# A change to a kernel

A Trainium2 kernel in Tile. Each change is traced through the code before it is run; then its result is given, and at the end why.

## The inputs

From the reference program:

~~~python
D_MODEL = 1024
BATCH = 1
SEQ = 4096
DEPTH = 1
A_DK = 128
A_DV = 128
A_HEADS = D_MODEL // (2 * A_DV)
CONV_K = 4
B_DK = 128
B_DV = 128
B_HEADS = D_MODEL // (2 * B_DV)
ROPE_BASE = 10000.0
CHUNK = 64
N_GROUPS = 8
EXPERTS_PER_GROUP = 8
N_EXPERTS = N_GROUPS * EXPERTS_PER_GROUP
TOP_K = 2
D_EXPERT = 256
EPS = 1e-6
A_QK = A_HEADS * A_DK
A_V = A_HEADS * A_DV
A_CONV = 2 * A_QK + A_V
B_QK = B_HEADS * B_DK
B_V = B_HEADS * B_DV
D_MIX = A_V + B_V
IN_SIZES = (A_QK, A_QK, A_V, A_V, A_HEADS, A_HEADS, B_QK, B_QK, B_V, B_V)
D_IN = sum(IN_SIZES)
kernel_name = "hybrid_deltanet_retention_hmoe"
_drawn_inputs = setup_inputs
def setup_inputs(seed: int = 0) -> dict:
    key = jax.random.key(seed)
    ks = jax.random.split(key, 20)
    f32 = jnp.float32
    def nrm(k, shape, scale):
        return jax.random.normal(k, shape, f32) * scale
    def gain(k, shape):
        return 1.0 + 0.02 * jax.random.normal(k, shape, f32)
    x = nrm(ks[0], (BATCH, SEQ, D_MODEL), 1.0)
    attn_norm = gain(ks[1], (DEPTH, D_MODEL))
    w_in = nrm(ks[2], (DEPTH, D_MODEL, D_IN), D_MODEL ** -0.5)
    conv_a = nrm(ks[3], (DEPTH, CONV_K, A_CONV), CONV_K ** -0.5)
    a_log = jnp.log(jax.random.uniform(ks[4], (DEPTH, A_HEADS), f32, 1.0, 16.0))
    dt = jnp.exp(jax.random.uniform(ks[5], (DEPTH, A_HEADS), f32, math.log(1e-3), math.log(1e-1)))
    dt_bias = dt + jnp.log(-jnp.expm1(-dt))
    norm_a = gain(ks[6], (DEPTH, A_DV))
    norm_b = gain(ks[7], (DEPTH, B_V))
    w_out = nrm(ks[8], (DEPTH, D_MIX, D_MODEL), D_MIX ** -0.5)
    ffn_norm = gain(ks[9], (DEPTH, D_MODEL))
    w_router_group = nrm(ks[10], (DEPTH, D_MODEL, N_GROUPS), D_MODEL ** -0.5)
    w_router_expert = nrm(ks[11], (DEPTH, D_MODEL, N_EXPERTS), D_MODEL ** -0.5)
    w_gate = nrm(ks[12], (DEPTH, N_EXPERTS, D_MODEL, D_EXPERT), D_MODEL ** -0.5)
    w_up = nrm(ks[13], (DEPTH, N_EXPERTS, D_MODEL, D_EXPERT), D_MODEL ** -0.5)
    w_down = nrm(ks[14], (DEPTH, N_EXPERTS, D_EXPERT, D_MODEL), D_EXPERT ** -0.5)
    final_norm = gain(ks[15], (D_MODEL,))
    return {"x": x, "attn_norm": attn_norm, "w_in": w_in, "conv_a": conv_a,
            "a_log": a_log, "dt_bias": dt_bias, "norm_a": norm_a, "norm_b": norm_b,
            "w_out": w_out, "ffn_norm": ffn_norm, "w_router_group": w_router_group,
            "w_router_expert": w_router_expert, "w_gate": w_gate, "w_up": w_up,
            "w_down": w_down, "final_norm": final_norm}
def setup_inputs(seed=0):
    import zlib
    import numpy as np
    out = dict(_drawn_inputs(seed))
    spreads = {}
    factors = {'norm_a': 14.963, 'norm_b': 15.061, 'final_norm': 8.196, 'ffn_norm': 5.98}
    for name, (base, spread) in spreads.items():
        noise = np.random.default_rng([zlib.crc32(name.encode()), seed]).standard_normal(out[name].shape)
        drawn = base * np.exp(spread * noise) if base else spread * noise
        out[name] = jnp.asarray(drawn.astype(out[name].dtype))
    for name, factor in factors.items():
        out[name] = (out[name] * factor).astype(out[name].dtype)
    return out
~~~

## The kernel

This version passes the check below. Parts that the changes do not touch are left out, as marked.

~~~python
import math
from contextlib import ExitStack
import numpy as np
import concourse.bass as bass
import concourse.tile as tile
from concourse import mybir
F32 = mybir.dt.float32
F32R = mybir.dt.float32r
BF = mybir.dt.bfloat16
I32 = mybir.dt.int32
AF = mybir.ActivationFunctionType
OP = mybir.AluOpType
PSUM = bass.MemoryType.PSUM
DRAM = bass.MemoryType.DRAM
P = 128
D = 1024
KC = D // P
T = 512
NT = T // P
EPS = 1e-6
HA = 4
DK = 128
GA, BA = 1536, 2048
QB, KB, VB, GB = 2056, 2568, 3080, 3592
NEXP, NGRP, EPG, DE = 64, 8, 8, 256
LEVELS = (1, 2, 4, 8, 16, 32, 64)
C_ID, C_UT, C_ONE, C_NEG = 0, 128, 256, 384
C_LV = 512
C_CV = C_LV + 128 * len(LEVELS)
C_EF = C_CV + 4
C_CB = C_EF + 4
C_N = C_CB + 512
def constants(S):
    i = np.arange(P)
    J, I = np.meshgrid(i, i, indexing="ij")
# ... lines 36 to 53 left out
    return c.astype(np.float32), rope
def rows(ap, off, pat):
    return bass.AP(tensor=ap.tensor, offset=ap.offset + off, ap=pat)
def mixer(tc, x, attn_norm, w_in, conv_a, a_log, dt_bias, norm_a, norm_b, cst, rope, mixed):
    nc = tc.nc
    S = x.shape[-2]
    DIN = w_in.shape[-1]
    with ExitStack() as ctx:
        cp = ctx.enter_context(tc.tile_pool(name="c", bufs=1))
        wp = ctx.enter_context(tc.tile_pool(name="w", bufs=2))
        xp = ctx.enter_context(tc.tile_pool(name="x", bufs=2))
        hp = ctx.enter_context(tc.tile_pool(name="h", bufs=1))
        gp = ctx.enter_context(tc.tile_pool(name="g", bufs=2))
        sp = ctx.enter_context(tc.tile_pool(name="s", bufs=2))
        pacc = ctx.enter_context(tc.tile_pool(name="pa", bufs=2, space=PSUM))
        ptr = ctx.enter_context(tc.tile_pool(name="pt", bufs=2, space=PSUM))
        psm = ctx.enter_context(tc.tile_pool(name="ps", bufs=4, space=PSUM))
        C = cp.tile([P, C_N], F32, name="cst")
# ... lines 72 to 76 left out
        prow = cp.tile([56, P], F32, name="prow")
        nc.sync.dma_start(prow[:48], rows(conv_a, 0, [[P, 48], [1, P]]))
        nc.sync.dma_start(prow[48:56], rows(attn_norm, 0, [[P, 8], [1, P]]))
        pcol = cp.tile([P, 56], F32, name="pcol")
        pp = ptr.tile([P, 512], F32, name="tr")
        nc.tensor.transpose(pp[:, :56], prow, ident[:56, :56])
        nc.vector.tensor_copy(pcol, pp[:, :56])
        nrow = cp.tile([P, 128 + 512 + 8], F32, name="nrow")
# ... lines 85 to 89 left out
        nega = cp.tile([P, 4], F32, name="nega")
# ... lines 91 to 93 left out
        ex = cp.tile([P, 16], F32, name="ex")
        nc.gpsimd.memset(ex[:, 0:8], -0.5)
        nc.gpsimd.memset(ex[:, 8:16], 0.5)
        halo = cp.tile([P, 12, 3], F32, name="halo")
        nc.gpsimd.memset(halo, 0.0)
        Sa = cp.tile([P, 4, P], F32, name="Sa")
        nc.gpsimd.memset(Sa, 0.0)
        Sb = cp.tile([P, 4, P], F32, name="Sb")
        nc.gpsimd.memset(Sb, 0.0)
        hh = hp.tile([P, KC, T], F32R, name="hh")
        hl = hp.tile([P, KC, T], F32R, name="hl")
        def load_w(c0, n):
            wh = wp.tile([P, KC, 264], F32R, name="wh")
            wl = wp.tile([P, KC, 264], F32R, name="wl")
            for k in range(KC):
                if k % 4 == 0:
                    raw = wp.tile([P, 4, 264], F32, name="wraw")
                    nc.sync.dma_start(raw[:, :, :n], rows(w_in, c0 + k * P * DIN, [[DIN, P], [P * DIN, 4], [1, n]]))
                sc = pcol[:, 48 + k:49 + k]
                nc.scalar.activation(wh[:, k, :n], raw[:, k % 4, :n], AF.Copy, scale=sc)
                nc.vector.scalar_tensor_tensor(wl[:, k, :n], raw[:, k % 4, :n], sc, wh[:, k, :n].bitcast(F32),
                                               op0=OP.mult, op1=OP.subtract)
            return wh, wl
        def proj_t(w, cc):
            wh, wl = w
            a = pacc.tile([P, T], F32, name="acc")
            for k in range(KC):
                s = slice(cc * P, cc * P + P)
                nc.tensor.matmul(a, wh[:, k, s], hh[:, k, :], start=(k == 0), stop=False)
                nc.tensor.matmul(a, wh[:, k, s], hl[:, k, :], start=False, stop=False)
                nc.tensor.matmul(a, wl[:, k, s], hh[:, k, :], start=False, stop=(k == KC - 1))
            return a
        def proj_n(w, tt, n):
            wh, wl = w
            a = pacc.tile([P, T], F32, name="acc")
            for k in range(KC):
                s = slice(tt * P, tt * P + P)
                nc.tensor.matmul(a[:, :n], hh[:, k, s], wh[:, k, :n], start=(k == 0), stop=False)
                nc.tensor.matmul(a[:, :n], hh[:, k, s], wl[:, k, :n], start=False, stop=False)
                nc.tensor.matmul(a[:, :n], hl[:, k, s], wh[:, k, :n], start=False, stop=(k == KC - 1))
            return a
        def silu_gate(a, nrm, n):
            th = gp.tile([P, 256], F32, name="th", bufs=1)
            nc.scalar.activation(th, a[:, :256], AF.Tanh, scale=0.5)
            gs = gp.tile([P, 256], F32, name="gs", bufs=8)
            nc.vector.scalar_tensor_tensor(gs, th, 1.0, a[:, :256], op0=OP.add, op1=OP.mult)
            nc.gpsimd.tensor_mul(gs.rearrange("p (a b) -> p a b", a=n), gs.rearrange("p (a b) -> p a b", a=n), nrm)
            return gs
        def norm_out(po, e, gs, t0, col):
            ss = sp.tile([P, 2], F32, name="ss", bufs=4)
            jk = sp.tile([P, P], BF, name="jk", bufs=2)
            for i in range(2):
                nc.scalar.activation(jk, po[:, i], AF.Square, accum_out=ss[:, i:i + 1])
            nc.vector.scalar_tensor_tensor(ss, ss, 1.0 / P, e, op0=OP.mult, op1=OP.add)
            nc.gpsimd.tensor_tensor(ss, ss, ex[:, 0:2], op=OP.pow)
            m = sp.tile([P, 2, P], F32, name="mx", bufs=3)
            for i in range(2):
                nc.vector.scalar_tensor_tensor(m[:, i], po[:, i], ss[:, i:i + 1], gs[:, i * P:i * P + P],
                                               op0=OP.mult, op1=OP.mult)
            nc.sync.dma_start(mixed[t0:t0 + P, col:col + 256], m.rearrange("p a b -> p (a b)"))
        for sb in range(S // T):
            t0 = sb * T
            st = sp.tile([P, 8], F32, name="st")
            for i in range(NT):
                xi = xp.tile([P, D], F32, name="xi", bufs=2)
                nc.sync.dma_start(xi, rows(x, (t0 + i * P) * D, [[D, P], [1, D]]))
                jx = gp.tile([P, D], BF, name="cv", bufs=1)
# ... lines 161 to 164 left out
                for q in range(2):
                    tr = ptr.tile([P, 4, P], F32, name="tr")
# ... lines 167 to 172 left out
            for pr in (1, 0):
# ... lines 174 to 176 left out
                if pr:
                    ba = gp.tile([P, NT, 8], F32, name="ba")
# ... lines 179 to 183 left out
                if pr:
                    co = gp.tile([P, 14, 16], F32, name="co")
                    v = lambda i: co[:, i]
                    v3 = lambda i: co[:, i].rearrange("p (a b) -> p a b", a=4)
                    BETA, GC, NEGC, EGC, DEC, ELAST = range(6)
                    TMP = 6
# ... lines 190 to 210 left out
                    pg = psm.tile([P, 512], F32, name="sm")
# ... lines 212 to 219 left out
                for wi, c0 in ((0, 0), (1, 512), (2, 1024)):
                    w = load_w(c0 + 256 * pr, 256)
                    if wi == 0:
                        qk = gp.tile([P, 2, 2, T], F32, name="qk")
                    elif wi == 2:
                        vt = gp.tile([P, 2, T], F32, name="vt", bufs=1)
                    for cc in range(2):
                        ch = wi * 4 + 2 * pr + cc
                        a = proj_t(w, cc)
                        xin = gp.tile([P, T + 3], F32, name="xin", bufs=2)
# ... lines 230 to 233 left out
                        cv = gp.tile([P, T], F32, name="cv", bufs=1)
# ... lines 235 to 242 left out
def gdn_pair(tc, sb, pr, co, gs, qkv, vt, L):
    nc = tc.nc
    sp, gp, ptr, psm, ex, Sa = L["sp"], L["gp"], L["ptr"], L["psm"], L["ex"], L["Sa"]
    ident, neg, C, norm_out = L["ident"], L["neg"], L["C"], L["norm_out"]
    BETA, GC, NEGC, EGC, DEC, ELAST = range(6)
# ... lines 248 to 250 left out
    tk = gp.tile([P, 6, 8], F32, name="tk")
    SSK, SSQ, RKI, BK, VS, EQ = range(6)
    kd = gp.tile([P, 2, NT, P], F32, name="kd", bufs=1)
    vr = gp.tile([P, 2, NT, P], F32, name="vr", bufs=1)
    jk = sp.tile([P, P], BF, name="jk", bufs=2)
    for i, h in enumerate(hs):
        tr = ptr.tile([P, NT, P], F32, name="tr")
# ... lines 258 to 262 left out
        tr = ptr.tile([P, NT, P], F32, name="tr")
# ... lines 264 to 276 left out
    at, qd, am = [], [], []
    for i, h in enumerate(hs):
        tr = ptr.tile([P, NT, P], F32, name="tr")
# ... lines 280 to 283 left out
        tr = ptr.tile([P, NT, P], F32, name="tr")
        for c in range(NT):
            nc.tensor.transpose(tr[:, c], col(GC, c, h).to_broadcast([P, P]), ident)
        E = gp.tile([P, NT, P], F32, name="E", bufs=1)
# ... lines 288 to 290 left out
        q = gp.tile([P, NT, P], F32, name="qd")
        nc.scalar.activation(q, tr, AF.Exp)
        nc.vector.tensor_tensor(q.rearrange("p a b -> p (a b)"), q.rearrange("p a b -> p (a b)"), qkv[:, i, 0], op=OP.mult)
        a_ = gp.tile([P, NT, P], F32, name="at")
        m_ = gp.tile([P, NT, P], F32, name="am")
        for c2 in range(2):
            g = psm.tile([P, 2, 256], F32, name="sm")
# ... lines 298 to 308 left out
    X, U = [None, None], [None, None]
    idb = ident[:, None, :].to_broadcast([P, NT, P])
    for li, m in enumerate(LEVELS):
        lv = C[:, C_LV + li * P:C_LV + li * P + P][:, None, :].to_broadcast([P, NT, P])
        mts = []
        for i in range(2):
            mt = gp.tile([P, NT, P], F32, name="mt", bufs=2)
            nc.gpsimd.tensor_tensor(mt, at[i], lv, op=OP.mult)
            mts.append(mt)
        for i in range(2):
            if m == 1:
                u = gp.tile([P, NT, P], F32, name="U")
                nc.vector.tensor_tensor(u, idb, mts[i], op=OP.subtract)
                tr = ptr.tile([P, NT, P], F32, name="tr")
                for c in range(NT):
                    nc.tensor.transpose(tr[:, c], u[:, c], ident)
                xx = gp.tile([P, NT, P], F32, name="X")
# ... lines 326 to 328 left out
            w = psm.tile([P, NT, P], F32, name="sm")
            for c in range(NT):
                nc.tensor.matmul(w[:, c], mts[i][:, c], X[i][:, c], start=True, stop=True)
            ws = gp.tile([P, NT, P], F32, name="ws")
            nc.scalar.activation(ws, w, AF.Copy)
            if m < 64:
                px = psm.tile([P, NT, P], F32, name="sm")
# ... lines 336 to 338 left out
            pu = psm.tile([P, NT, P], F32, name="sm")
# ... lines 340 to 342 left out
    for c in range(NT):
        cs = slice(c * P, c * P + P)
        pk = psm.tile([P, 2, P], F32, name="sm")
        for i, h in enumerate(hs):
            nc.tensor.matmul(pk[:, i], qkv[:, i, 1, cs], Sa[:, h], start=True, stop=True)
        r = sp.tile([P, 2, P], F32, name="r")
        for i, h in enumerate(hs):
            nc.vector.scalar_tensor_tensor(r[:, i], pk[:, i], col(NEGC, c, h), vr[:, i, c], op0=OP.mult, op1=OP.add)
        pz = psm.tile([P, 2, P], F32, name="sm")
        for i, h in enumerate(hs):
            nc.tensor.matmul(pz[:, i], U[i][:, c], r[:, i], start=True, stop=True)
        y = sp.tile([P, 2, P], F32, name="y")
        for i, h in enumerate(hs):
            nc.scalar.activation(y[:, i], pz[:, i], AF.Copy, scale=tkc(BK, i, c))
        po = psm.tile([P, 2, P], F32, name="sm")
# ... lines 358 to 360 left out
        pS = psm.tile([P, 2, P], F32, name="sm")
# ... lines 362 to 366 left out
def ret_pair(tc, sb, pr, L):
    nc = tc.nc
    sp, gp, ptr, psm, Sb = L["sp"], L["gp"], L["ptr"], L["psm"], L["Sb"]
# ... lines 370 to 373 left out
    rt = gp.tile([P, NT, 192], F32, name="rt")
    nc.sync.dma_start(rt, rows(rope, t0 * 192, [[192, P], [P * 192, NT], [1, 192]]))
    qk = []
    for c0 in (QB, KB):
        w = load_w(c0 + 256 * pr, 256)
        for i in range(NT):
            a = proj_n(w, i, 256)[:, :256].rearrange("p (h s d) -> p h s d", h=2, s=2)
            b = sp.tile([P, 2, 2, 64], F32, name="rb")
            cos = rt[:, i, 0:64]
            sin = rt[:, i, 64:192].rearrange("p (s d) -> p s d", s=2)
            o = gp.tile([P, 2, 2, 64], F32, name="rqk", bufs=9)
# ... lines 385 to 393 left out
    for i in range(NT):
        a = proj_n(w, i, 256)
        v = gp.tile([P, 2, P], F32, name="rv", bufs=5)
# ... lines 397 to 404 left out
    for c in range(NT):
        q, k = qk[c], qk[NT + c]
        tr = ptr.tile([P, 4, P], F32, name="tr")
# ... lines 408 to 410 left out
        qkt = gp.tile([P, 4, P], F32, name="qkt")
        nc.scalar.activation(qkt, tr, AF.Copy)
        pA = psm.tile([P, 2, P], F32, name="sm")
        for j in range(2):
            nc.tensor.matmul(pA[:, j], qkt[:, 2 + j], qkt[:, j], start=True, stop=True)
        am = gp.tile([P, 2, P], F32, name="ram")
        nc.vector.tensor_tensor(am, pA, utri[:, None, :].to_broadcast([P, 2, P]), op=OP.mult)
        po = psm.tile([P, 2, P], F32, name="sm")
# ... lines 419 to 421 left out
        pS = psm.tile([P, 2, P], F32, name="sm")
# ... lines 423 to 431 left out
NOV = 128
HALF = NEXP // 2
CAPS = [256, 232, 212, 196, 188, 180, 176, 168, 160, 156, 152, 148, 144, 140, 136, 134, 132, 130,
        128, 128, 124, 120, 118, 116, 112, 108, 104, 100, 96, 92, 84, 76]
ORDER = ([r for k in range(16) for r in (k, 16 + k)] + [r for k in range(16) for r in (16 + k, k)])
NTILE = [1 + (CAPS[r] > P) for r in ORDER]
def constants2():
    i = np.arange(P)
    J, I = np.meshgrid(i, i, indexing="ij")
# ... lines 441 to 457 left out
    def __init__(self, hi, lo):
        self.hi, self.lo = hi, lo
def mm3(nc, out, pairs):
    n = len(pairs)
    for i, (a, b) in enumerate(pairs):
        nc.tensor.matmul(out, a.hi, b.hi, start=(i == 0), stop=False)
        nc.tensor.matmul(out, a.hi, b.lo, start=False, stop=False)
        nc.tensor.matmul(out, a.lo, b.hi, start=False, stop=(i == n - 1))
def post(tc, x, mixed, w_out, ffn_norm, wrg, wre, cst2, x1, tab, perm, info, out):
    nc = tc.nc
    S = x.shape[-2]
    with ExitStack() as ctx:
        cp = ctx.enter_context(tc.tile_pool(name="c1", bufs=1))
        wp = ctx.enter_context(tc.tile_pool(name="w1", bufs=2))
        ap = ctx.enter_context(tc.tile_pool(name="a1", bufs=2))
        sp = ctx.enter_context(tc.tile_pool(name="s1", bufs=2))
        pacc = ctx.enter_context(tc.tile_pool(name="pa1", bufs=3, space=PSUM))
        ptr = ctx.enter_context(tc.tile_pool(name="pt1", bufs=3, space=PSUM))
        psm = ctx.enter_context(tc.tile_pool(name="ps1", bufs=2, space=PSUM))
        C = cp.tile([P, C2_N], F32, name="cst2")
        nc.sync.dma_start(C, cst2)
        ident = C[:, C2_ID:C2_ID + P]
        usb = cp.tile([P, P], BF, name="usb")
        nc.vector.tensor_copy(usb, C[:, C2_US:C2_US + P])
        oneb = cp.tile([P, P], BF, name="oneb")
        nc.vector.tensor_copy(oneb, C[:, C2_ONE:C2_ONE + P])
        ex = cp.tile([P, 8], F32, name="ex")
        nc.gpsimd.memset(ex, -0.5)
        zt = cp.tile([P, 512], F32, name="zt")
# ... lines 487 to 493 left out
        prow = cp.tile([8, P], F32, name="prow1")
        nc.sync.dma_start(prow, rows(ffn_norm, 0, [[P, 8], [1, P]]))
        pc = cp.tile([P, 8], F32, name="pcol1")
        pp = ptr.tile([P, 4, P], F32, name="tr")
        nc.tensor.transpose(pp[:, 0, :8], prow, ident[:8, :8])
        nc.vector.tensor_copy(pc, pp[:, 0, :8])
        wrr = cp.tile([P, KC, 72], F32, name="wrr")
        nc.sync.dma_start(wrr[:, :, 0:8], rows(wrg, 0, [[8, P], [P * 8, KC], [1, 8]]))
        nc.sync.dma_start(wrr[:, :, 8:72], rows(wre, 0, [[64, P], [P * 64, KC], [1, 64]]))
        wr = Split(cp.tile([P, KC, 72], F32R, name="wrh"), cp.tile([P, KC, 72], F32R, name="wrl"))
# ... lines 504 to 507 left out
        wo = Split(cp.tile([P, KC, D], F32R, name="woh"), cp.tile([P, KC, D], F32R, name="wol"))
        for k in range(KC):
            raw = wp.tile([P, D], F32, name="wraw1", bufs=3)
# ... lines 511 to 513 left out
        oacc = cp.tile([P, 64], BF, name="oacc")
        nc.gpsimd.memset(oacc, 0.0)
        oaf = cp.tile([P, 64], F32, name="oaf")
        nc.gpsimd.memset(oaf, 0.0)
        rev = C[:, C2_REV:C2_REV + 8]
        def split_t(src, hi, lo, sl):
            for q in range(2):
                tr = ptr.tile([P, 4, P], F32, name="tr")
                for j in range(4):
                    nc.tensor.transpose(tr[:, j], src[:, (4 * q + j) * P:(4 * q + j + 1) * P], ident)
                s = (slice(None), slice(4 * q, 4 * q + 4), sl)
                nc.scalar.activation(hi[s], tr, AF.Copy)
                nc.vector.tensor_tensor(lo[s], tr, hi[s].bitcast(F32), op=OP.subtract)
        scat = []
        for sb in range(S // T):
            t0 = sb * T
            rst = sp.tile([P, 8], F32, name="rst")
            xT = Split(ap.tile([P, KC, T], F32R, name="xh", bufs=1), ap.tile([P, KC, T], F32R, name="xl", bufs=1))
            for i in range(NT):
                m = ap.tile([P, D], F32, name="m")
                nc.sync.dma_start(m, mixed[t0 + i * P:t0 + (i + 1) * P, :])
                xi = ap.tile([P, D], F32, name="xi1")
                nc.sync.dma_start(xi, rows(x, (t0 + i * P) * D, [[D, P], [1, D]]))
                mT = Split(ap.tile([P, KC, P], F32R, name="mh"), ap.tile([P, KC, P], F32R, name="ml"))
                split_t(m, mT.hi, mT.lo, slice(0, P))
                for h in range(2):
                    a = pacc.tile([P, T], F32, name="acc")
# ... lines 541 to 545 left out
                jx = ap.tile([P, D], BF, name="jx", bufs=1)
# ... lines 547 to 550 left out
            lp = pacc.tile([P, T], F32, name="acc")
            mm3(nc, lp[:72], [(Split(wr.hi[:, k], wr.lo[:, k]), Split(xT.hi[:, k], xT.lo[:, k])) for k in range(KC)])
            lt = sp.tile([72, T], F32, name="lt")
            nc.vector.tensor_copy(lt, lp[:72])
            tr = ptr.tile([P, 4, P], F32, name="tr")
            for i in range(NT):
                nc.tensor.transpose(tr[:, i, :72], lt[:, i * P:i * P + P], ident[:72, :72])
            L = sp.tile([P, NT, 72], F32, name="L")
# ... lines 559 to 561 left out
            def t4(n=None):
                cnt[0] += 1
                return sp.tile([P, NT] if n is None else [P, NT, n], F32, name=f"r{cnt[0]}")
            b8 = lambda a: a[:, :, None].to_broadcast([P, NT, 8])
            revb = rev[:, None, :].to_broadcast([P, NT, 8])
            AX = mybir.AxisListType.X
            def first_max(v):
                mx, eq, kx, oh = t4(), t4(8), t4(), t4(8)
                nc.vector.tensor_reduce(mx, v, axis=AX, op=OP.max)
                nc.vector.tensor_tensor(eq, v, b8(mx), op=OP.is_equal)
                nc.vector.tensor_tensor(eq, eq, revb, op=OP.mult)
                nc.vector.tensor_reduce(kx, eq, axis=AX, op=OP.max)
                nc.vector.tensor_tensor(oh, eq, b8(kx), op=OP.is_equal)
                return mx, kx, oh
            def softmax_sum(v, mx):
                e, z = t4(8), t4()
                nc.vector.tensor_tensor(e, v, b8(mx), op=OP.subtract)
                nc.scalar.activation(e, e, AF.Exp)
                nc.vector.tensor_reduce(z, e, axis=AX, op=OP.add)
                nc.vector.reciprocal(z, z)
                return z
# ... lines 583 to 604 left out
            E = [t4(), t4()]
# ... lines 606 to 608 left out
            OH = []
            for oh in (oh1, oh2):
                o = sp.tile([P, NT, 8, 8], BF, name=f"OH{len(OH)}")
# ... lines 612 to 614 left out
            ob = sp.tile([P, NT, 64], BF, name="ob")
            nc.vector.tensor_tensor(ob, OH[0], OH[1], op=OP.add)
            pf = psm.tile([P, NT, 64], F32, name="pf")
# ... lines 618 to 627 left out
            osum = sp.tile([P, 64], F32, name="osum")
# ... lines 629 to 631 left out
            R = sp.tile([P, 2, NT, 8], F32, name="R")
# ... lines 633 to 638 left out
            di = sp.tile([P, 2, NT], I32, name="di")
# ... lines 640 to 653 left out
        cn = psm.tile([P, NT, 64], F32, name="pf")
        nc.tensor.matmul(cn[:, 0], oneb, oacc, start=True, stop=True)
        nc.tensor.matmul(cn[:64, 1, 0:2], oacc, oneb[:, 0:2], start=True, stop=True)
        cr = sp.tile([P, 64], F32, name="cr")
        nc.vector.tensor_copy(cr, cn[:, 0])
        q = sp.tile([64, 16], F32, name="q")
        cc = lambda i: q[:, i:i + 1]
        nc.vector.tensor_copy(cc(0), cn[:64, 1, 0:1])
        jk = sp.tile([64, 64], F32, name="jk1")
        gr = sp.tile([64, 4, 8], F32, name="gr")
        gi = sp.tile([64, 8], I32, name="gi")
        gt, gk, gh = gr[:, 0], gr[:, 1], gr[:, 2]
        nc.vector.tensor_reduce(gt, cr[:64].rearrange("p (g e) -> p g e", g=8), axis=mybir.AxisListType.X, op=OP.add)
        gq = sp.tile([64, 2, 8, 8], F32, name="gq")
# ... lines 668 to 672 left out
        nc.vector.tensor_tensor(gq[:, 0], gq[:, 0], gq[:, 1], op=OP.add)
        nc.vector.tensor_reduce(gk, gq[:, 0], axis=mybir.AxisListType.X, op=OP.add)
        nc.vector.tensor_scalar(gi, gk, 0.5, 0.25, op0=OP.mult, op1=OP.add)
        nc.vector.tensor_copy(gk, gi)
        nc.vector.tensor_scalar(gi, gk, 0.5, -0.25, op0=OP.mult, op1=OP.add)
        nc.vector.tensor_copy(gh, gi)
        nc.vector.scalar_tensor_tensor(gk, gh, -2.0, gk, op0=OP.mult, op1=OP.add)
        nc.vector.scalar_tensor_tensor(gt, gk, 1.0, C[:64, C2_G:C2_G + 8], op0=OP.mult, op1=OP.mult, accum_out=cc(12))
        nc.vector.scalar_tensor_tensor(jk, cr[:64], cc(0), C[:64, C2_LT:C2_LT + 64], op0=OP.is_equal, op1=OP.mult)
        nc.vector.scalar_tensor_tensor(jk, cr[:64], cc(0), jk, op0=OP.is_gt, op1=OP.add)
        nc.vector.scalar_tensor_tensor(jk.rearrange("p (g e) -> p g e", g=8), gk[:, :, None].to_broadcast([64, 8, 8]),
                                       cc(12), jk.rearrange("p (g e) -> p g e", g=8), op0=OP.is_equal, op1=OP.mult,
                                       accum_out=cc(3))
        nc.vector.tensor_scalar(cc(10), cc(3), HALF / 2 - 0.5, -float(NEXP), op0=OP.is_gt, op1=OP.mult)
        nc.vector.scalar_tensor_tensor(cc(10), cc(10), HALF + 1.0, cc(12), op0=OP.add, op1=OP.mult)
        nc.vector.scalar_tensor_tensor(cc(3), cc(3), 2.0, cc(10), op0=OP.mult, op1=OP.add)
        oh = sp.tile([64, 64], F32, name="oh")
        nc.vector.tensor_scalar(oh, C[:64, C2_I64:C2_I64 + 64], cc(3), None, op0=OP.is_equal)
        nc.vector.scalar_tensor_tensor(jk, oh, 1.0, C[:64, C2_CAP:C2_CAP + 64], op0=OP.mult, op1=OP.mult,
                                       accum_out=cc(4))
        nc.vector.scalar_tensor_tensor(cc(11), cc(4), 1.0 / 1024, cc(3), op0=OP.mult, op1=OP.add)
        pr = psm.tile([P, NT, 64], F32, name="pf")
        nc.tensor.matmul(pr[:, 0], C[:64, C2_P:C2_P + 1].to_broadcast([64, P]), oh, start=True, stop=True)
        nc.tensor.matmul(pr[:, 1], cc(11).to_broadcast([64, P]), ident[:64, :64], start=True, stop=True)
        pi = sp.tile([1, 64], I32, name="pi")
        nc.vector.tensor_copy(pi, pr[:1, 0])
        nc.sync.dma_start(perm, pi)
        rk = sp.tile([P, 64], F32, name="rk")
        nc.vector.tensor_copy(rk, pr[:, 1])
        nc.sync.dma_start(info[:, 0:64], rk)
        nc.vector.tensor_tensor(cc(5), cc(0), cc(4), op=OP.subtract)
        nc.vector.scalar_tensor_tensor(jk[:, :32], C[:64, C2_TH:C2_TH + 32], cc(5), C[:64, C2_ONE:C2_ONE + 32],
                                       op0=OP.is_lt, op1=OP.mult, accum_out=cc(6))
        pm = psm.tile([P, NT, 64], F32, name="pf")
        nc.tensor.matmul(pm[:64, 0, 0:2], C[:64, C2_US:C2_US + 64], cc(6).to_broadcast([64, 2]), start=True, stop=True)
        nc.tensor.matmul(pm[:, 0, 2:4], C[:64, C2_ONE:C2_ONE + P], cc(6).to_broadcast([64, 2]), start=True, stop=True)
        nc.vector.tensor_copy(cc(7), pm[:64, 0, 0:1])
        nc.vector.tensor_add(cc(8), cc(7), cc(6))
        io = sp.tile([64, 3, NOV], F32, name="io")
        nc.gpsimd.iota(io[:, 0], pattern=[[1, NOV]], base=0, channel_multiplier=0, allow_small_or_imprecise_dtypes=True)
        nc.vector.tensor_scalar(io[:, 1], io[:, 0], cc(7), None, op0=OP.is_ge)
        nc.vector.scalar_tensor_tensor(io[:, 1], io[:, 0], cc(8), io[:, 1], op0=OP.is_lt, op1=OP.mult)
# ... lines 715 to 718 left out
        po = psm.tile([P, NT, 64], F32, name="pf")
        pof = po.rearrange("p a b -> p (a b)")
        nc.tensor.matmul(pof[:, 0:NOV], C[:64, C2_P:C2_P + 1].to_broadcast([64, P]), io[:, 1], start=True, stop=True)
        nc.tensor.matmul(pof[:, NOV:2 * NOV], C[:64, C2_ONE:C2_ONE + P], io[:, 2], start=True, stop=True)
        ov = sp.tile([P, 2 * NOV + 1], F32, name="ov")
        nc.vector.tensor_copy(ov[:, :2 * NOV], pof)
        nc.vector.tensor_copy(ov[:, 2 * NOV:], pm[:, 0, 2:3])
        nc.sync.dma_start(info[:, 64:64 + 2 * NOV + 1], ov)
def moe(tc, ffn_norm, w_gate, w_up, w_down, final_norm, cst2, x1, tab, perm, info, out):
    nc = tc.nc
    S = out.shape[-2]
    TS = S + P
    orow = bass.AP(tensor=out.tensor, offset=out.offset, ap=[[D, S], [1, D]])
    BIG = 16384.0
    NX, NGU, NDN = 11, 6, 3
    with ExitStack() as ctx:
        cp = ctx.enter_context(tc.tile_pool(name="c2", bufs=1))
        wp = ctx.enter_context(tc.tile_pool(name="w2", bufs=2))
        ap = ctx.enter_context(tc.tile_pool(name="a2", bufs=2))
        sp = ctx.enter_context(tc.tile_pool(name="s2", bufs=2))
        pacc = ctx.enter_context(tc.tile_pool(name="pa2", bufs=2, space=PSUM))
        py = ctx.enter_context(tc.tile_pool(name="py2", bufs=2, space=PSUM))
        ptr = ctx.enter_context(tc.tile_pool(name="pt2", bufs=2, space=PSUM))
        pm = cp.tile([1, 64], I32, name="pm")
        nc.sync.dma_start(pm, perm)
        inf = cp.tile([P, 64 + 2 * NOV + 1], F32, name="inf")
        nc.sync.dma_start(inf, info)
        C = cp.tile([P, C2_N], F32, name="cst2m")
        nc.sync.dma_start(C, cst2)
        ident = C[:, C2_ID:C2_ID + P]
        i64 = C[:, C2_I64:C2_I64 + 64]
        prow = cp.tile([8, P], F32, name="prow2")
        nc.sync.dma_start(prow, rows(ffn_norm, 0, [[P, 8], [1, P]]))
        pc = cp.tile([P, 8], F32, name="pcol2")
        pp = ptr.tile([P, 4, P], F32, name="tr")
        nc.tensor.transpose(pp[:, 0, :8], prow, ident[:8, :8])
        nc.vector.tensor_copy(pc, pp[:, 0, :8])
        fn = cp.tile([P, D], F32, name="fn")
        nc.sync.dma_start(fn, rows(final_norm, 0, [[0, P], [1, D]]))
        nc.vector.tensor_scalar(fn, fn, -1.0, None, op0=OP.add)
        ex = cp.tile([P, 1], F32, name="ex2")
        nc.gpsimd.memset(ex, -0.5)
        rk = inf[:, 0:64]
        ovi = cp.tile([1, 2 * NOV + 1], I32, name="ovi")
        nc.vector.tensor_copy(ovi, inf[:1, 64:])
        xgs = [cp.tile([P, D], F32, name=f"xg{i}") for i in range(NX)]
        for t in xgs:
            nc.gpsimd.memset(t, 0.0)
        def expert(e):
            return nc.sync.value_load(e, min_val=0, max_val=NEXP - 1)
        class Weights:
            def __init__(self, e):
                self.e, self.reg, self.gu, self.raw, self.dn = e, None, [None, None], None, None
            def index(self):
                if self.reg is None:
                    self.reg = expert(self.e)
                return bass.ds(self.reg, 1)
            def fetch(self, j):
                if j < 2:
                    self.gu[j] = r = wp.tile([P, 4, T], F32, name="gu", bufs=NGU)
                    for s, w in ((0, w_gate), (1, w_up)):
                        src = w[0, self.index(), j * T:j * T + T, :].rearrange("a (k p) d -> p (a k) d", p=P)
                        nc.sync.dma_start(r[:, :, s * DE:s * DE + DE], src)
                else:
                    self.raw = wp.tile([P, 2, D], F32, name="dn", bufs=NDN)
                    nc.sync.dma_start(self.raw, w_down[0, self.index()].rearrange("a (k p) d -> p (a k) d", p=P))
            def split(self):
                self.dn = Split(wp.tile([P, 2, D], F32R, name="dh"), wp.tile([P, 2, D], F32R, name="dl"))
                for k in range(2):
                    nc.scalar.activation(self.dn.hi[:, k], self.raw[:, k], AF.Copy)
                    nc.vector.tensor_tensor(self.dn.lo[:, k], self.raw[:, k], self.dn.hi[:, k].bitcast(F32),
                                            op=OP.subtract)
        SEC, INV, RST, WT = 1, 2, 3, 4
        def meta(M, n, selfkey, loop):
            f = sp.tile([P, 6, 16], F32, name="mf")
            ix = sp.tile([P, 3, 16], I32, name="mi")
            v = lambda i: f[:, i, :n]
            w = lambda i: M[:, :n, i]
            lk = ap.tile([P, D], F32, name="g").rearrange("p (n e) -> p n e", e=64)[:, :n]
            nc.vector.tensor_tensor(lk, i64[:, None, :].to_broadcast([P, n, 64]),
                                    w(1)[:, :, None].to_broadcast([P, n, 64]), op=OP.is_equal)
            nc.vector.tensor_tensor(lk, lk, rk[:, None, :].to_broadcast([P, n, 64]), op=OP.mult)
            nc.vector.tensor_reduce(v(0), lk, axis=mybir.AxisListType.X, op=OP.add)
            nc.vector.tensor_copy(ix[:, 2, :n], v(0))
            nc.vector.tensor_copy(v(5), ix[:, 2, :n])
            nc.vector.tensor_tensor(v(0), v(0), v(5), op=OP.subtract)
            nc.vector.scalar_tensor_tensor(v(1), v(0), 1024.0, w(2), op0=OP.mult, op1=OP.is_le)
            if loop:
                nc.vector.tensor_scalar(v(2), w(1), 100.0, 1000.0, op0=OP.mult, op1=OP.add)
                nc.vector.tensor_mul(v(1), v(1), v(2))
            else:
                nc.vector.tensor_scalar(v(1), v(1), 1000.0, None, op0=OP.mult)
            nc.vector.tensor_add(v(0), v(5), v(1))
            sec = v(SEC)
            nc.vector.tensor_tensor(sec, v(0), selfkey, op=OP.is_lt)
            nc.vector.tensor_mul(sec, sec, w(5))
            for j, m in ((0, w(5)), (1, sec)):
                nc.vector.scalar_tensor_tensor(v(5), m, -BIG, w(0), op0=OP.mult, op1=OP.add)
                nc.vector.tensor_scalar(ix[:, j, :n], v(5), BIG, None, op0=OP.add)
            nc.vector.scalar_tensor_tensor(v(RST), w(4), 1.0, w(5), op0=OP.add, op1=OP.subtract)
            nc.vector.reciprocal(v(5), v(RST))
            nc.vector.tensor_tensor(v(INV), v(5), sec, op=OP.mult)
            nc.vector.tensor_tensor(v(INV), v(5), v(INV), op=OP.subtract)
            nc.vector.scalar_tensor_tensor(v(WT), v(RST), -1.0, sec, op0=OP.add, op1=OP.mult)
            nc.vector.tensor_tensor(v(WT), v(RST), v(WT), op=OP.subtract)
            nc.vector.scalar_tensor_tensor(v(WT), w(3), 0.5, v(WT), op0=OP.mult, op1=OP.mult)
            return f, ix
        done, gathers = [], []
        def free_of(ins, others, why):
            for o in others:
                tc.declare_no_dep(ins, o, reason=why)
        class Rows:
            def __init__(self, place, fx, n, xg, R):
                self.place, (self.f, self.ix), self.n, self.xg, self.R = place, fx, n, xg, R
                self.G = -(-R // 16) * 16
            def col(self, i):
                return self.f[:, i, self.n:self.n + 1]
            def idx(self, i):
                return bass.IndirectOffsetOnAxis(ap=self.ix[:self.G, i, self.n:self.n + 1], axis=0)
            def gather(self):
                nc.gpsimd.indirect_dma_start(out=self.xg[:self.G], out_offset=None, in_=x1, in_offset=self.idx(0),
                                             bounds_check=S - 1, oob_is_err=False)
            def scale(self):
                nc.scalar.activation(self.xg, self.xg, AF.Copy, scale=self.col(RST))
            def turn(self, xT, o):
                R = self.R
                for q in range(2):
                    tr = ptr.tile([P, 4, P], F32, name="tr")
                    for j in range(4):
                        nc.tensor.transpose(tr[:, j, :R], self.xg[:R, (4 * q + j) * P:(4 * q + j + 1) * P],
                                            ident[:R, :R])
                    nc.vector.tensor_tensor(xT[:, 4 * q:4 * q + 4, o:o + R], tr[:, :, :R],
                                            pc[:, 4 * q:4 * q + 4, None].to_broadcast([P, 4, R]), op=OP.mult)
            def down(self, w, h, o):
                R, self.y = self.R, []
                for c in range(2):
                    y = py.tile([P, T], F32, name="y")
                    s = slice(c * T, c * T + T)
                    mm3(nc, y[:R], [(Split(h.hi[:, k, o:o + R], h.lo[:, k, o:o + R]),
                                     Split(w.hi[:, k, s], w.lo[:, k, s])) for k in range(2)])
                    self.y.append(y)
            def gather_y(self):
                gy = nc.gpsimd.indirect_dma_start(out=self.xg[:self.G], out_offset=None, in_=orow,
                                                  in_offset=self.idx(1), bounds_check=S - 1, oob_is_err=False)
                gathers.append(gy.ins)
                free_of(gy.ins, [so for e, so in done if e >= self.place - 1],
                        "neighbours in the order share no token")
            def add(self):
                R = self.R
                for c in range(2):
                    s = slice(c * T, c * T + T)
                    nc.vector.scalar_tensor_tensor(self.xg[:R, s], self.y[c][:R], self.f[:R, WT, self.n:self.n + 1],
                                                   self.xg[:R, s], op0=OP.mult, op1=OP.add)
            def square(self):
                self.ss = sp.tile([P, 2], F32, name="ss2", bufs=4)
                self.g = ap.tile([P, D], F32, name="g")
                nc.scalar.activation(self.g, self.xg, AF.Square, accum_out=self.ss[:, 0:1])
            def rms(self):
                ss = self.ss
                nc.vector.tensor_scalar(ss[:, 0:1], ss[:, 0:1], 1.0 / D, EPS, op0=OP.mult, op1=OP.add)
                nc.gpsimd.tensor_tensor(ss[:, 1:2], ss[:, 0:1], ex, op=OP.pow)
            def gain(self):
                nc.scalar.activation(self.g, fn, AF.Copy, scale=self.col(SEC), bias=1.0)
            def norm(self):
                ss = self.ss
                nc.vector.tensor_scalar(ss[:, 1:2], ss[:, 1:2], self.col(SEC), self.col(INV), op0=OP.mult, op1=OP.add)
                nc.vector.scalar_tensor_tensor(self.xg, self.xg, ss[:, 1:2], self.g, op0=OP.mult, op1=OP.mult)
            def scatter(self):
                so = nc.gpsimd.indirect_dma_start(out=orow, out_offset=self.idx(0), in_=self.xg[:self.G],
                                                  in_offset=None, bounds_check=S - 1, oob_is_err=False)
                free_of(so.ins, gathers + [i for _, i in done], "rows of other tokens, or gathered before")
                done.append((self.place, so.ins))
        class Expert:
            def __init__(self, w, tiles):
                self.w, self.tiles = w, tiles
                self.R = sum(t.R for t in tiles)
            def each(self, f):
                for t in self.tiles:
                    getattr(t, f)()
            def turn(self, i):
                if i == 0:
                    self.xT = ap.tile([P, KC, 2 * P], F32, name="xT")
                if i < len(self.tiles):
                    self.tiles[i].turn(self.xT, i * P)
            def up(self, i):
                R = self.R
                o = pacc.tile([P, 2, 2 * P], F32, name="gu"[i])
                for b in range(2):
                    for k in range(KC):
                        nc.tensor.matmul(o[:, b, :R], self.w.gu[k // 4][:, k % 4, i * DE + b * P:i * DE + b * P + P],
                                         self.xT[:, k, :R], start=(k == 0), stop=(k == KC - 1))
                if i == 0:
                    self.g = o
                else:
                    self.u = o
            def silu(self):
                R = self.R
                g, u = self.g[:, :, :R], self.u[:, :, :R]
                h = ap.tile([P, 2, 2 * P], F32, name="h", bufs=1)[:, :, :R]
                hi, lo = (ap.tile([P, 2, 2 * P], F32R, name=n)[:, :, :R] for n in ("hh", "hl"))
                nc.scalar.activation(h, g, AF.Tanh, scale=0.5)
                nc.vector.scalar_tensor_tensor(h, h, 1.0, g, op0=OP.add, op1=OP.mult)
                nc.vector.tensor_tensor(h, h, u, op=OP.mult)
                nc.scalar.activation(hi, h, AF.Copy)
                nc.vector.tensor_tensor(lo, h, hi.bitcast(F32), op=OP.subtract)
                self.h = Split(hi, lo)
            def down(self):
                for i, t in enumerate(self.tiles):
                    t.down(self.w.dn, self.h, i * P)
        G = 8
        tabe = tab.rearrange("(e s) w -> e s w", e=NEXP)
        first = np.cumsum([0] + NTILE)
        def table(i0):
            M = sp.tile([P, 16, 8], F32, name="M")
            for i in range(i0, i0 + G):
                n, k = int(first[i] - first[i0]), NTILE[i]
                src = tabe[bass.ds(expert(pm[0:1, i:i + 1]), 1), 0:k * P, :].rearrange("e (s p) w -> p (e s) w", p=P)
                nc.sync.dma_start(M[:, n:n + k], src)
            n = int(first[i0 + G] - first[i0])
            key = C[:, C2_KEY + int(first[i0]):C2_KEY + int(first[i0]) + n]
            return lambda: meta(M, n, key, False)
        with tc.manual_schedule():
            W = [Weights(pm[0:1, e:e + 1]) for e in range(NEXP)]
            gq = [(e, j) for e in range(NEXP) for j in range(2)]
            dq = list(range(NEXP))
            def fetch_gu(e):
                while gq and 2 * gq[0][0] + gq[0][1] <= 2 * e + NGU + 1:
                    n, j = gq.pop(0)
                    W[n].fetch(j)
            def fetch_dn(e):
                while dq and dq[0] <= e + NDN:
                    W[dq.pop(0)].fetch(2)
            X, tb, pend = [], {}, {}
            def new(e):
                if e < NEXP:
                    ts = []
                    for i in range(NTILE[e]):
                        t = int(first[e]) + i
                        ts.append(Rows(e, tb[e // G], t - int(first[e - e % G]), xgs[t % NX],
                                       min(P, CAPS[ORDER[e]] - i * P)))
                    X.append(Expert(W[e], ts))
                    X[e].each("gather")
            tb[0] = table(0)()
# ... lines 962 to 969 left out
            for e in range(NEXP + 2):
                c, n, m, p, q = (X[i] if 0 <= i < len(X) else None for i in (e, e + 1, e + 2, e - 1, e - 2))
                if e % G == 3 and e + 5 < NEXP:
                    pend[(e + 5) // G] = table(e + 5)
# ... lines 974 to 998 left out
                if e % G == 4 and (e + 4) // G in pend:
                    tb[(e + 4) // G] = pend[(e + 4) // G]()
# ... lines 1001 to 1005 left out
        K = nc.values_load(ovi[0:1, 2 * NOV:2 * NOV + 1], min_val=0, max_val=NOV)
        with tc.For_i(0, K, 1) as j:
# ... lines 1008 to 1010 left out
            M = sp.tile([P, 16, 8], F32, name="M")
            nc.sync.dma_start(M[:, 0], tab[bass.ds(w.reg * TS + o, P), :])
            sk = sp.tile([P, 2], F32, name="sk")
            nc.sync.dma_start(sk[:, 0:1], info[:, bass.ds(j + 64, 1)])
            nc.vector.tensor_scalar(sk[:, 1:2], sk[:, 0:1], 100.0, 1000.0, op0=OP.mult, op1=OP.add)
            fx = meta(M, 1, sk[:, 1:2], True)
            done.clear()
# ... lines 1018 to 1020 left out
            w.split()
            x = Expert(w, [Rows(NEXP + 2, fx, 0, xgs[0], P)])
            for f in ("gather", "scale"):
                x.each(f)
# ... lines 1025 to 1031 left out
def body(tc, x, attn_norm, w_in, conv_a, a_log, dt_bias, norm_a, norm_b, w_out, ffn_norm, wrg, wre,
         w_gate, w_up, w_down, final_norm, cst, rope, cst2, out, parts=7, mixed_in=None):
    S = x.shape[-2]
    with tc.tile_pool(name="dr", bufs=1, space=DRAM) as dp:
        mixed = mixed_in if mixed_in is not None else dp.tile([S, D], F32, name="mixed")
        x1 = dp.tile([S, D], F32, name="x1")
        tab = dp.tile([NEXP * (S + P), 8], F32, name="tab")
        perm = dp.tile([1, 64], I32, name="perm")
        info = dp.tile([P, 64 + 2 * NOV + 1], F32, name="info")
# ... lines 1041 to 1046 left out
_INS = ["x", "attn_norm", "w_in", "conv_a", "a_log", "dt_bias", "norm_a", "norm_b", "w_out", "ffn_norm",
        "w_router_group", "w_router_expert", "w_gate", "w_up", "w_down", "final_norm"]
def kernel(**inputs):
    import concourse.bacc as bacc
    from concourse.bass_utils import run_bass_kernel_spmd
    arrays = {n: np.ascontiguousarray(inputs[n]) for n in _INS}
    S = arrays["x"].shape[1]
    arrays["cst"], arrays["rope"] = constants(S)
    arrays["cst2"] = constants2()
    arrays = {f"in_{n}_dram": a for n, a in arrays.items()}
    nc = bacc.Bacc("TRN2", target_bir_lowering=False, num_devices=1)
    args = [nc.dram_tensor(n, a.shape, mybir.dt.from_np(a.dtype), kind="ExternalInput").ap()
            for n, a in arrays.items()]
    out = nc.dram_tensor("out_0_dram", (1, S, D), F32, kind="ExternalOutput").ap()
    with tile.TileContext(nc) as tc:
        body(tc, *args, out)
    r = run_bass_kernel_spmd(nc, [arrays], core_ids=[0])
    return r.results[0]["out_0_dram"]
~~~

## The check

Each version is built for the chip and then run in the instruction-level simulator with its race detector on. The run must end, and the outputs must be finite and agree with the reference within bounds. A version can fail by a data race, a semaphore race, a deadlock, NaN or inf, wrong values, a read of memory that it has not written, or a refusal by the build. The simulator fills memory that was never written with NaN and refuses most reads of bytes that still belong to an earlier tile. Tile gives a tile its slot at its first write; tiles of one tag take their slots in the order in which the code first writes them, while other ready work may be reordered; a deadlock over slots is found when the kernel is built.

## Change 1, to the kernel above

~~~diff
--- before.py
+++ after.py
@@ -794,11 +794,12 @@
             ix = sp.tile([P, 3, 16], I32, name="mi")
             v = lambda i: f[:, i, :n]
             w = lambda i: M[:, :n, i]
-            lk = ap.tile([P, D], F32, name="g").rearrange("p (n e) -> p n e", e=64)[:, :n]
-            nc.vector.tensor_tensor(lk, i64[:, None, :].to_broadcast([P, n, 64]),
-                                    w(1)[:, :, None].to_broadcast([P, n, 64]), op=OP.is_equal)
-            nc.vector.tensor_tensor(lk, lk, rk[:, None, :].to_broadcast([P, n, 64]), op=OP.mult)
-            nc.vector.tensor_reduce(v(0), lk, axis=mybir.AxisListType.X, op=OP.add)
+            for i in range(n):
+                j = sp.tile([P, 64], F32, name="lk")
+                nc.vector.scalar_tensor_tensor(j, i64, M[:, i, 1:2], rk, op0=OP.is_equal, op1=OP.mult,
+                                               accum_out=f[:, 0, i:i + 1])
+                if i % 4 == 3:
+                    yield
             nc.vector.tensor_copy(ix[:, 2, :n], v(0))
             nc.vector.tensor_copy(v(5), ix[:, 2, :n])
             nc.vector.tensor_tensor(v(0), v(0), v(5), op=OP.subtract)
@@ -809,12 +810,14 @@
             else:
                 nc.vector.tensor_scalar(v(1), v(1), 1000.0, None, op0=OP.mult)
             nc.vector.tensor_add(v(0), v(5), v(1))
+            yield
             sec = v(SEC)
             nc.vector.tensor_tensor(sec, v(0), selfkey, op=OP.is_lt)
             nc.vector.tensor_mul(sec, sec, w(5))
             for j, m in ((0, w(5)), (1, sec)):
                 nc.vector.scalar_tensor_tensor(v(5), m, -BIG, w(0), op0=OP.mult, op1=OP.add)
                 nc.vector.tensor_scalar(ix[:, j, :n], v(5), BIG, None, op0=OP.add)
+            yield
             nc.vector.scalar_tensor_tensor(v(RST), w(4), 1.0, w(5), op0=OP.add, op1=OP.subtract)
             nc.vector.reciprocal(v(5), v(RST))
             nc.vector.tensor_tensor(v(INV), v(5), sec, op=OP.mult)
@@ -823,6 +826,12 @@
             nc.vector.tensor_tensor(v(WT), v(RST), v(WT), op=OP.subtract)
             nc.vector.scalar_tensor_tensor(v(WT), w(3), 0.5, v(WT), op0=OP.mult, op1=OP.mult)
             return f, ix
+        def finish(steps):
+            while True:
+                try:
+                    next(steps)
+                except StopIteration as end:
+                    return end.value
         done, gathers = [], []
         def free_of(ins, others, why):
             for o in others:
@@ -936,7 +945,7 @@
                 nc.sync.dma_start(M[:, n:n + k], src)
             n = int(first[i0 + G] - first[i0])
             key = C[:, C2_KEY + int(first[i0]):C2_KEY + int(first[i0]) + n]
-            return lambda: meta(M, n, key, False)
+            return meta(M, n, key, False)
         with tc.manual_schedule():
             W = [Weights(pm[0:1, e:e + 1]) for e in range(NEXP)]
             gq = [(e, j) for e in range(NEXP) for j in range(2)]
@@ -948,7 +957,7 @@
             def fetch_dn(e):
                 while dq and dq[0] <= e + NDN:
                     W[dq.pop(0)].fetch(2)
-            X, tb, pend = [], {}, {}
+            X, tb = [], {}
             def new(e):
                 if e < NEXP:
                     ts = []
@@ -958,7 +967,7 @@
                                        min(P, CAPS[ORDER[e]] - i * P)))
                     X.append(Expert(W[e], ts))
                     X[e].each("gather")
-            tb[0] = table(0)()
+            tb[0] = finish(table(0))
             fetch_gu(-1)
             fetch_dn(-1)
             for e in (0, 1, 2):
@@ -969,8 +978,8 @@
             X[0].turn(1)
             for e in range(NEXP + 2):
                 c, n, m, p, q = (X[i] if 0 <= i < len(X) else None for i in (e, e + 1, e + 2, e - 1, e - 2))
-                if e % G == 3 and e + 5 < NEXP:
-                    pend[(e + 5) // G] = table(e + 5)
+                if e % G == 0 and e + G < NEXP:
+                    pend = table(e + G)
                 new(e + 3)
                 if n:
                     n.turn(0)
@@ -996,8 +1005,11 @@
                     fetch_gu(e)
                     c.w.split()
                     fetch_dn(e)
-                if e % G == 4 and (e + 4) // G in pend:
-                    tb[(e + 4) // G] = pend[(e + 4) // G]()
+                if e - e % G + G < NEXP:
+                    if e % G < 4:
+                        next(pend)
+                    elif e % G == 4:
+                        tb[e // G + 1] = finish(pend)
                 if m:
                     m.each("scale")
                 if p:
@@ -1013,7 +1025,7 @@
             sk = sp.tile([P, 2], F32, name="sk")
             nc.sync.dma_start(sk[:, 0:1], info[:, bass.ds(j + 64, 1)])
             nc.vector.tensor_scalar(sk[:, 1:2], sk[:, 0:1], 100.0, 1000.0, op0=OP.mult, op1=OP.add)
-            fx = meta(M, 1, sk[:, 1:2], True)
+            fx = finish(meta(M, 1, sk[:, 1:2], True))
             done.clear()
             gathers.clear()
             for i in range(3):
~~~

### Trace

**Step 1. The diff, hunk by hunk.**
- `meta` body: the [P, n, 64] lookup in an `ap` "g" tile becomes n fused instructions, each writing a [P, 64] "lk" tile (`sp`, 2 slots) and one column `f[:, 0, i:i + 1]` by `accum_out`. There is a `yield` after each fourth.
- Two further `yield`s: one after `v(0)` is formed, one after the index writes to `ix`.
- `finish` drains a generator and returns its value.
- `table` returns the generator. Its M loads are still issued at the call.
- `pend` becomes a single name, and the prologue uses `finish(table(0))`.
- `table(e + G)` moves from `e % G == 3` to `e % G == 0`.
- One `next(pend)` runs at each of `e % G` = 0..3, and `finish` at 4.
- The overflow loop uses `finish(meta(...))`.

**Step 2. Can the generator run out early, so that `next` raises StopIteration?**
CAPS exceeds 128 for r = 0..17. Group 0 of ORDER is 0,16,1,17,2,18,3,19, giving 2+2+2+2+2+1+2+1 = 14 tiles. Group 1 is 4,20,5,21,6,22,7,23, giving 12. Groups 2 and 3 give 12, group 4 gives 14 and groups 5 to 7 give 12. With n = 12 or 14 the loop yields at i = 3, 7, 11. Two later yields make five. Four `next` calls consume four and `finish` takes the fifth and the return. The last trip also works: at e = 56, `56 + 8 < 64` is false, and so is `e - e % G + G < NEXP` for e = 56..63 and for 64, 65. No stale `pend` is advanced.

**Step 3. Is the new lookup legal and equal?**
`i64` and `rk` are [P, 64] F32 in SBUF, and `M[:, i, 1:2]` is a [P, 1] pointer scalar. The result is (i64 == expert) * rk, summed into column i. One term is non-zero, so the sum equals the old reduce. The same instruction form with `is_equal`, `mult` and `accum_out` stands in `post`. Later reads of `v(0)` cover columns 0..n-1, and the loop writes each of them. For n = 1 no yield occurs at i = 0, and `finish` passes the remaining two. The local `j` is a tile, then the integer of the later `for`; no read mixes them. "lk" adds 2 x 256 bytes per partition, which is small.

**Step 4. M slots.**
M is first written by the sync-queue DMAs in `table`. At e = 8 the M of group 2 needs the slot of group 0's M, whose readers all ended in the prologue `finish`. At e = 16 group 3 reuses group 1's slot, whose last reader was issued at e = 4. That closes M.

**Step 5. When are `f` and `ix` first written, and whose slots do they take?**
Both come from `sp`, `bufs=2`, with tags "mf" and "mi". Group g+1 takes the slots of group g-1. `ix` is first written by `tensor_copy(ix[:, 2, :n], v(0))`, which follows the yield at i = 11. That is the fourth `next`, at e = 8g + 3 (for n = 14, columns 12 and 13 also fall in this call). `f` is first written by the `accum_out` at i = 0, in the first `next`, at e = 8g. Previously both were first written at e = 8g + 4.

For g = 0: at e = 0, group 1's `f` takes the free second slot, and group 0 holds the first. Nothing conflicts.
For g = 1: at e = 8, group 2's `f` needs the slot of group 0's `f`.

**Step 6. Is group 0's `f` still to be read after that point at e = 8?**
The last expert of group 0 is 7. At e = 8 it is `p`, and at e = 9 it is `q`. The readers of `f` late in a row tile's life are `add` (WT), `gain` (SEC) and `norm` (SEC and INV). `scatter` follows `norm`, since it sends the normalised `xg`, and reads `ix` only.
The bodies of most stages are left out, yet the printed lines bound them. After the `next(pend)` block come `if m: m.each("scale")` and then `if p:`, whose body comes last in the iteration. So `p` still has work after the new write. `q` is also unpacked from X and the loop runs to `NEXP + 2`, so at e = 65 only `q` = 63 exists and its final stage must be there.
Trying each possibility for expert 7: if the trailing `p` work at e = 8 is `norm` or anything before it, an `f` read is issued after the new write. If it were `scatter`, nothing would remain for `q` at e = 9. Either way `self.col(SEC), self.col(INV)` of `norm` is issued after group 2's first `accum_out`, at the end of e = 8 or at e = 9.

**Step 7. What does the slot rule make of this?**
A tile's release depends on all its accessors, the later ones included. The `accum_out` into group 2's `f` must therefore wait for expert 7's `norm` on group 0's `f`. Both are VectorE instructions: `nc.vector.scalar_tensor_tensor` in `meta`, `nc.vector.tensor_scalar` in `norm`. The loop stands under `with tc.manual_schedule():`, whose name and use indicate that the written order is kept. The Trainium skill, in "PSUM — Partial Sum Buffer", says that VectorE's queue is strict FIFO. The earlier instruction would thus wait for one placed behind it on its own queue, a cycle.

**Step 8. Might a second slot or reordering break the cycle?**
The other "mf" slot holds group 1's `f`, which experts 8, 9, 10 and 11 are using at e = 8, so it is not free. If the scheduler could lift `norm` ahead of the blocked instruction, the cycle would dissolve, since `norm` needs nothing of group 2. Only a manual schedule that reorders would permit this, and its exact behaviour is not printed.

**Step 9. Remaining places.**
`tb[e // G + 1] = finish(pend)` at e = 4 gives tb[1]. `new(e + 3)` first wants tb[1] at e = 5, for expert 8, which is after it. At e = 52 tb[7] is set, ahead of e = 53. The "g" tag loses one user per group, and `square` remains the first writer of its own tiles. "lk" tiles have one writer and no later reader, so their release is immediate. In the overflow loop the tiles are made and used in order.

**Step 10. Weighing.**
Arithmetic, yield counts and table timing hold. The one fault is the lifetime of "mf": its first write moved from e = 8g + 4 to e = 8g, while expert 8g - 1 still has to read the old tile and only two slots exist. It is first met at e = 8. The forecast is a slot deadlock, found when the kernel is built, with the remaining doubt resting on whether the manual schedule keeps the written order.

Verdict before the run: it deadlocks (chance of passing: 10 in 100).

### Result

The version deadlocked.

~~~text
DeadlockException: Deadlock detected!
Tile mf_33531 (needed by I-33534, InstTensorScalarPtr from kernel.py::799) is waiting for a slot of tag 'mf' (without tag= or offset=, a tile's tag is its name) of pool 's2' (bufs=2); all of that tag's slots are held by mf_31963, mf_32279.
Tile tr_33620 (needed by I-33621, InstMatmult from kernel.py::857) is waiting for a slot of tag 'tr' (without tag= or offset=, a tile's tag is its name) of pool 'pt2' (bufs=2); all of that tag's slots are held by tr_33566, tr_33572.
Tile gu_33649 (needed by I-33659, InstDMACopy from kernel.py::781) is waiting for a slot of tag 'gu' (without tag= or offset=, a tile's tag is its name) of pool 'w2' (bufs=6); all of that tag's slots are held by gu_33157, gu_33169, gu_33288, gu_33300, gu_33508, gu_33520.
If the tiles on a line above must be live at the same time, raise bufs= for their tag or give some of them another tag.
  line 1073, in kernel: with tile.TileContext(nc) as tc:
~~~

## Trying a fix

Steps 5 to 7 found this. `mf_33531`, first written by the lookup at line 799, is group 2's `f`; `mf_31963` and `mf_32279` are those of groups 0 and 1. A third slot keeps the early start; the `tr` and `gu` waits likely follow from this stall.

~~~diff
--- before.py
+++ after.py
@@ -791,5 +791,5 @@
         SEC, INV, RST, WT = 1, 2, 3, 4
         def meta(M, n, selfkey, loop):
-            f = sp.tile([P, 6, 16], F32, name="mf")
+            f = sp.tile([P, 6, 16], F32, name="mf", bufs=3)
             ix = sp.tile([P, 3, 16], I32, name="mi")
             v = lambda i: f[:, i, :n]
~~~

Group g+1 now takes the slot of group g-2, whose last expert has long finished. The extra slot costs 6 x 16 x 4 = 384 bytes per partition. `ix` is first written at e = 8g + 3, after expert 8g - 1 was `q` at 8g + 1, so two `mi` slots should do. `M` was last read in an earlier group's `finish`. What remains is a tight SBUF total or a fault in the left-out stages, and neither seems likely. Chance of passing: 90 in 100.

The patched version passed the check.

The run confirms that a third `mf` slot is enough and that two `mi` slots suffice, as forecast. It does not confirm that expert 7 at e = 8 is the blocked reader, which rests on left-out stage bodies; the patched version was not run on a chip. The patch cures the fault for the check, keeps the split lookup and its early start, and gives up 384 bytes per partition.

## Why change 1 failed

Tile decides the case: a tile takes its slot at its first write, and a slot is released only after every accessor of the tile that holds it. Before the change, group g+1's `f` was first written at e = 8g + 4, when expert 8g - 1 had left even its turn as `q`, so two slots were enough.

On a chip. The build stops while the instructions are being ordered, so no program exists and nothing reaches a chip.

The trace in hindsight. Step 5 decided it, by dating the first write of `f` to e = 8g rather than 8g + 4, and step 6 added that expert 7 still reads group 0's `f`. Step 5 also held in dating the first write of `ix` to the fourth `next`, at e = 8g + 3, and the patched version passes with `mi` left at two slots. Step 6 rested on left-out stage bodies, bounded by `if p:` and `NEXP + 2`. Step 7 inferred from the name `manual_schedule` that the written order holds. The first result settles the doubt of step 8: no reordering dissolved the cycle. The blocked write is that of e = 8, since `mf_33531` is group 2's tile; neither run shows which instruction still had to read group 0's `f`, or on which trip.

To carry over. When a computation is cut into steps that are issued earlier, find the new first write of each tile it fills and count which older tiles of that tag still have reads or writes issued later, against `bufs`.
